# A change to a kernel

A Trainium2 kernel in raw Bass. Each change is traced through the code before it is run; then its result is given, and at the end why.

## The inputs

From the reference program:

~~~python
D_MODEL = 1024
BATCH = 1
SEQ = 1024
DEPTH = 1
MIX_WIDTH = D_MODEL
ATTN_WIDTH = MIX_WIDTH // 2
POOL_WIDTH = MIX_WIDTH - ATTN_WIDTH
HEAD_DIM = 64
N_HEADS = ATTN_WIDTH // HEAD_DIM
POOL_WINDOWS = (2, 4, 8, 16)
N_POOL_GROUPS = len(POOL_WINDOWS)
POOL_GROUP = POOL_WIDTH // N_POOL_GROUPS
D_FF = 4 * D_MODEL
PLE_DIM = 256
Q_BLOCK = 128
LN_EPS = 1e-5
RMS_EPS = 1e-6
DN_ALPHA = float((2 * DEPTH) ** 0.25)
DN_BETA = float((8 * DEPTH) ** -0.25)
PROJ_WIDTH = 3 * ATTN_WIDTH + POOL_WIDTH
_first_inputs = first_inputs
_narrow_inputs = first_inputs
CHUNK = 64
MIX_WIDTH_2 = D_MODEL
CONV_CH = MIX_WIDTH_2 // 2
CONV_WIDTH = 31
CONV_GROUPS = 8
HGRN_WIDTH = MIX_WIDTH_2 - CONV_CH
HGRN_HEADS = 4
HGRN_DK = HGRN_WIDTH // HGRN_HEADS
HGRN_DV = HGRN_WIDTH // HGRN_HEADS
IN_COLS = 2 * CONV_CH + 4 * HGRN_WIDTH
D_FF_2 = 4 * D_MODEL
GN_EPS = 1e-5
_first_inputs_2 = second_inputs
_narrow_inputs_2 = second_inputs
N_MEM = 256
EPS = 1e-6
MLSTM_HEADS = 4
QKV_BLOCK = 4
def setup_inputs(seed=0):
    out = dict(first_inputs(seed))
    for name, value in second_inputs(seed + 1).items():
        if name != "x":
            out[name + "_2"] = value
    for name, value in third_inputs(seed + 2).items():
        if name != "x":
            out[name + "_3"] = value
    return out
def setup_inputs(seed=0):
    import zlib
    import numpy as np
    out = dict(_drawn_inputs(seed))
    spreads = {}
    factors = {'g_norm_3': 2.792, 'conv_b_3': 10.27, 'g_head_3': 5.899, 'g_mem_3': 2.978}
    for name, (base, spread) in spreads.items():
        noise = np.random.default_rng([zlib.crc32(name.encode()), seed]).standard_normal(out[name].shape)
        drawn = base * np.exp(spread * noise) if base else spread * noise
        out[name] = __import__('jax').numpy.asarray(drawn.astype(out[name].dtype))
    for name, factor in factors.items():
        out[name] = (out[name] * factor).astype(out[name].dtype)
    return out
~~~

## The kernel

This version passes the check below. Parts that the changes do not touch are left out, as marked.

~~~python
import numpy as np
import concourse.bass as bass
import concourse.mybir as mybir
F32 = mybir.dt.float32
F32R = mybir.dt.float32r
ALU = mybir.AluOpType
ACT = mybir.ActivationFunctionType
AX = mybir.AxisListType
P = 128
S = 1024
D = 1024
NT = S // P
NK = D // P
HALF = 512
COLS = 512
NBANK = 4
D_FF = 4096
ADA = 6 * D // 8
ALPHA = float(2.0 ** 0.25)
N_HEADS = 8
HEAD_DIM = 64
POOL_WINDOWS = (2, 4, 8, 16)
PLE = 256
LN_EPS = 1e-5
# ... lines 25 to 28 left out
class Link:
    def __init__(self, sem):
        self.sem, self.n = sem, 0
# ... lines 32 to 35 left out
class Weights:
    def __init__(self, nc, sem):
        self.loaded = [sem("weights_loaded_0"), sem("weights_loaded_1")]
        self.mm_done = sem("mm_done")
        self.bank_free = sem("bank_free")
        self.issued = 0
        self.used = 0
        self.outs = 0
        self.ends = []
# ... lines 45 to 55 left out
def chunk(w, c, rows=0):
    return w[rows:rows + D, c * COLS:(c + 1) * COLS].rearrange("(k p) n -> p k n", p=P)
def pe_chunk(pe, m, lhs, rhs, n_out, wait_before=None):
    wt = m.wt
# ... lines 60 to 74 left out
def pe_feature_chunk(pe, m, xT, width=S, **kw):
# ... lines 76 to 79 left out
def pe_token_chunk(pe, m, xT, tiles=NT, **kw):
    pe_chunk(pe, m, lambda w, g, k: xT[:, k, g * P:(g + 1) * P], lambda w, g, k: w[:, k, :], tiles, **kw)
def high_part(m, dve, hi, x):
    return dve.tensor_copy(m.parts(hi), x)
def low_part(m, dve, hi, x):
    return dve.tensor_tensor(m.parts(x), x, m.parts(hi).bitcast(F32), ALU.subtract)
def split_products(m, pe, out, lhs, rhs, first, last):
    pe.matmul(out, m.parts(lhs[0]), m.parts(rhs[0]), start=first, stop=False)
    pe.matmul(out, m.parts(lhs[0]), m.parts(rhs[1]), start=False, stop=False)
    return pe.matmul(out, m.parts(lhs[1]), m.parts(rhs[0]), start=False, stop=last)
# ... lines 90 to 92 left out
def split_weights(dve, m, n, hi):
    dve.wait_ge(m.wt.loaded[n % 2], 16 * (n // 2 + 1))
    split_operand(dve, m, m.wbuf[:, n % 2], hi)
def split_first(dve, m, x, x_high, n, w_high):
    split_operand(dve, m, x[:, :, 0:HALF], x_high[:, :, 0:HALF])
    split_weights(dve, m, n, w_high)
    split_operand(dve, m, x[:, :, HALF:S], x_high[:, :, HALF:S])
def pe_split_chunk(pe, m, x, x_high, w_high, at, feature, first=False, wait_before=None):
    wt = m.wt
    slot = m.wbuf[:, wt.used % 2]
    for g in range(8):
        pe.wait_ge(m.split_done, at - 1 if first and g == 0 else at)
        G = wt.outs
        pe.wait_ge(wt.bank_free, G + 1)
        if wait_before:
            wait_before(g)
        for k in range(NK):
            if feature:
                w = [t[:, k, (g // 2) * P:(g // 2 + 1) * P] for t in (w_high, slot)]
                v = [t[:, k, (g % 2) * HALF:(g % 2 + 1) * HALF] for t in (x_high, x)]
                mm = split_products(m, pe, m.bank[:, G % NBANK, :], w, v, k == 0, k == NK - 1)
            else:
                low = x(k) if callable(x) else x[:, k, :]
                v = [x_high[:, k, g * P:(g + 1) * P], low[:, g * P:(g + 1) * P]]
                mm = split_products(m, pe, m.bank[:, G % NBANK, :], v, [t[:, k, :] for t in (w_high, slot)], k == 0, k == NK - 1)
        mm.then_inc(wt.mm_done, 1)
        wt.outs += 1
    wt.used += 1
def quarter(t, h):
    return t[:, 4 * h:4 * h + 4, :].rearrange("p a (b n) -> p (a b) n", n=COLS)
def ln_stats(dve, m, i, src, link):
    link(dve, dve.bn_stats(m.stats[:, i % 2, 0, :], src[:, 0:HALF]))
# ... lines 125 to 146 stand in the diff
        for g in range(2):
            if i >= 1:
                pe.wait_ge(self.copied, 2 * i + g - 1)
            for k in range(4):
                t = pe.transpose(m.bank[:, 6 + g, k * P:(k + 1) * P],
                                 m.X[:, i, (4 * g + k) * P:(4 * g + k + 1) * P], m.ident)
            t.then_inc(self.turned, 1)
# ... lines 154 to 160 left out
    def scalar_root(self, act, i):
        m = self.m
        mv = m.mv[:, i % 2]
        act.wait_ge(self.var_ready, i + 1)
# ... lines 165 to 177 stand in the diff
        if v is not None:
            sp.dma_start(m.gb[:, at, :], v.partition_broadcast(P)).then_inc(m.gb_in, 16)
            n += 1
    m.gb_count += 16 * n
def pool_steps(m, pool, u, g, w, buf_a, buf_b, diff_ready):
# ... lines 183 to 188 left out
        pool.wait_ge(m.pool_link.sem, m.pool_link.n)
        src, bufs, d = dst, bufs[::-1], 2 * d
    m.pool_link(pool, pool.tensor_tensor(src[:, 0:w], src[:, 0:w], m.poolfix[:, g, 0:w], ALU.mult))
# ... lines 192 to 207 stand in the diff
        @block.sync
        def _(sp):
            for i in range(4, NT):
                sp.dma_start(m.X[:, i, :], a.x0_spill[i]).then_inc(m.x_again, 16)
            load_gb(sp, m, a.ln1_g, a.ln1_b)
            for ap in following:
                wt.load(sp, m.wbuf, ap)
        @block.tensor
        def _(pe):
            def products(c, before=None):
                slot = m.wbuf[:, (n0 + c) % 2]
# ... lines 219 to 236 left out
        def _(dve):
            dve.wait_ge(wt.loaded[(n0 + 1) % 2], 16 * ((n0 + 1) // 2 + 1))
            m.dve_link(dve, high_part(m, dve, w_high[1], m.wbuf[:, (n0 + 1) % 2]))
            low_part(m, dve, w_high[1], m.wbuf[:, (n0 + 1) % 2]).then_inc(ready, 1)
            dve.wait_ge(m.x_again, 16 * NT)
            def add(i, n):
                G = base + NT * n + i
                c = slice(n * COLS, (n + 1) * COLS)
                old = m.R[4][:, 4 + i, c] if i < 4 else m.X[:, i, c]
                dve.wait_ge(wt.mm_done, G + 1)
                dve.scalar_tensor_tensor(m.X[:, i, c], old, ALPHA, m.bank[:, G % NBANK, :], op0=ALU.mult,
# ... lines 248 to 258 stand in the diff
            for i in range(NT):
                if i + 1 < NT:
                    norm.scalar_root(act, i + 1)
# ... lines 262 to 268 stand in the diff
    OUTS = UP + DOWN
    high_ready, x_split, w_split, squared, h_ready, x_back = (m.sem(f"{name}_{x}") for x in (
        "high_ready", "x_split", "w_split", "squared", "h_ready", "x_back"))
    n0, base = wt.used, wt.outs
    assert wt.issued == n0 + 2 and base % NBANK == 0
    slot = [(n0 + c) % 2 for c in range(2)]
    loaded0 = [16 * ((n0 + c) // 2) for c in range(2)]
    wt.plan([UP, DOWN] * parts)
    up_k = w_up.rearrange("(k p) n -> p k n", p=P)
    down_k = w_down.rearrange("(j k p) (h n) -> j p k h n", p=P, k=COLS // P, h=2)
    w_low = [m.wbuf[:, slot[c]] for c in range(2)]
# ... lines 280 to 286 stand in the diff
        ada_k = ada.rearrange("(h k p) (j n) -> j h p k n", p=P, h=2, n=ADA)
        ada_w, ada_sum = m.extra[:, 0:4 * ADA].rearrange("p (k n) -> p k n", n=ADA), m.extra[:, 4 * ADA:5 * ADA]
        a_out, m.mod_in = m.mod_spill, m.sem("ple_mod_in")
        m.mod_rows = m.extra[:, 0:5 * ADA].rearrange("p (j n) -> p j n", n=ADA)
    def h_place(t, g):
        return t[:, g % 4, (g // 4) * HALF:(g // 4 + 1) * HALF]
    with nc.Block() as block:
        @block.sync
        def _(sp):
            def load(c, mm_needed, dst, ap):
                sp.wait_ge(wt.mm_done, mm_needed)
                sp.dma_start(dst, ap).then_inc(wt.loaded[slot[c]], 16)
# ... lines 299 to 337 left out
        def _(pe):
            def part(j, before=None):
# ... lines 340 to 350 left out
                pe.wait_ge(w_split, 2 * j + 2)
                for g in range(DOWN):
# ... lines 353 to 355 left out
                    if g % 8 == 0:
                        pe.wait_ge(h_ready, UP * j + 4 * (g // 8) + 4)
                    pe.wait_ge(wt.bank_free, base + OUTS * j + UP + g + 1)
# ... lines 359 to 371 left out
        def _(dve):
            def split(x, hi, n, done):
                high_part(m, dve, hi, x).then_inc(high_ready, 1)
                dve.wait_ge(high_ready, n + 1)
                low_part(m, dve, hi, x).then_inc(done, 1)
            def split_x(half, n):
                split(m.xT[:, :, half * HALF:(half + 1) * HALF], xh[:, half], n, x_split)
            def split_w(c, j, n):
                dve.wait_ge(wt.loaded[slot[c]], loaded0[c] + 16 * (j + 1))
# ... lines 381 to 388 stand in the diff
            def down(j, g):
                i, n = g // 2, g % 2
# ... lines 391 to 400 stand in the diff
                        split_w(1, j, h0 + 2)
# ... lines 402 to 418 stand in the diff
            if x_spill is not None:
                dve.wait_ge(x_back, 16 * NT)
            for i in range(NT):
                down(j, 2 * i)
# ... lines 423 to 434 stand in the diff
            for g in range(UP):
                square(parts - 1, g)
            tail.scalar(act)
        if ada is not None:
            @block.gpsimd
            def _(pool):
# ... lines 441 to 457 left out
                part(0)
                with pool.Fori(1, parts) as j:
                    part(j)
# ... lines 461 to 472 stand in the diff
        self.norm.tensor_rest(pe)
    def scalar(self, act):
        self.norm.scalar_root(act, 0)
        for i in range(NT):
            if i + 1 < NT:
                self.norm.scalar_root(act, i + 1)
            self.norm.scalar_copy(act, i)
def per_layer_embedding(nc, m, a, following):
    wt = m.wt
    tail = Tail(m, "ln3", "layer norm", m.mod[:, 8:16], m.mod[:, 0:8], at=0)
    x_high, w_high = m.R[3], [quarter(m.R[4], h) for h in range(2)]
    wt.plan([8, 8])
    base = wt.outs
    p_in, turned, copied, ple_done, ple_free, gate_ready, gated = (m.sem(f"ple_{x}") for x in (
# ... lines 487 to 494 left out
    n_col = ADA // P
    with nc.Block() as block:
        @block.sync
# ... lines 498 to 506 stand in the diff
                sp.wait_ge(tail.x_ready, i + 1)
                sp.dma_start(a.x_spill[i], m.X[:, i, :]).then_inc(m.spilled, 16)
        @block.tensor
        def _(pe):
            pe.wait_ge(p_in, 32)
            for k in range(2):
                for half in range(2):
                    n = 2 * k + half
                    if n >= 2:
                        pe.wait_ge(copied, n - 1)
# ... lines 517 to 519 left out
                    t.then_inc(turned, 1)
            pe.wait_ge(copied, 4)
            def ple(n):
                def go(g):
                    q = n * NT + g
                    if q >= 2:
                        pe.wait_ge(ple_free, q - 1)
                    for k in range(2):
                        mm = pe.matmul(m.bank[:, 4 + q % 2, :], p_T[:, k, g * P:(g + 1) * P],
                                       w_ple[:, k, n * COLS:(n + 1) * COLS], start=(k == 0), stop=(k == 1))
                    mm.then_inc(ple_done, 1)
                return go
            def modulation(n):
                j0, j1 = mod_sets[n]
                pe.wait_ge(parts_in, 16 * n + 16)
                for j in range(j0, j1):
                    for i in range(n_col):
                        mm = pe.matmul(m.bank[:, 7, n_col * j + i:n_col * j + i + 1], mod_rows[:, j - j0, i * P:(i + 1) * P],
# ... lines 538 to 556 stand in the diff
                dve.wait_ge(gate_ready, q + 1)
                dve.wait_ge(ple_done, q + 1)
                dve.tensor_tensor(gate[q % 2], gate[q % 2], m.bank[:, 4 + q % 2, :], ALU.mult).then_inc(ple_free, 1)
                dve.wait_ge(ple_free, q + 1)
                m.dve_link(dve, dve.tensor_tensor(x, x, gate[q % 2], ALU.add))
                dve.sem_inc(gated, 1)
            def modulation(n):
                c0, c1 = n_col * mod_sets[n][0], n_col * mod_sets[n][1]
                dve.wait_ge(mod_done, n + 1)
                m.dve_link(dve, dve.tensor_tensor(m.mod[:, c0:c1], m.bank[:, 7, c0:c1], m.cols("b_ada", c0, c1 - c0), ALU.add))
# ... lines 567 to 574 stand in the diff
            for i in range(NT):
                take(1, i)
                tail.vector(dve, i)
        @block.scalar
        def _(act):
            for n in range(4):
                act.wait_ge(turned, n + 1)
                act.activation(p_T[:, n // 2, (n % 2) * HALF:(n % 2 + 1) * HALF], m.bank[:, 6 + n % 2, :],
                               ACT.Copy).then_inc(copied, 1)
            def gate_out(q):
                act.wait_ge(wt.mm_done, base + q + 1)
                if q >= 2:
                    act.wait_ge(gated, q - 1)
                act.activation(gate[q % 2], m.bank[:, (base + q) % NBANK, :], ACT.Sigmoid).then_inc(gate_ready, 1)
                act.wait_ge(gate_ready, q + 1)
                act.sem_inc(wt.bank_free, 1)
# ... lines 591 to 593 left out
class Tail:
    LAG = 3
    def __init__(self, m, name, kind, gain, offset, gate=None, at=1):
        self.m, self.kind, self.gain, self.offset, self.gate = m, kind, gain, offset, gate
        self.stat_ready, self.root_ready, self.x_ready, self.x_root, self.rows_ready, self.turned, self.copied = (
            m.sem(f"{name}_{s}") for s in ("stat_ready", "root_ready", "x_ready", "x_root", "rows_ready", "turned", "copied"))
        self.xh, self.junk = [m.R[4][:, at + b, :] for b in range(2)], [m.R[4][:, at + 2 + b, :] for b in range(2)]
# ... lines 601 to 606 stand in the diff
        mv = m.mv[:, i % 2]
        if self.kind == "layer norm":
            st = m.stats[:, i % 2]
            dve.bn_stats(st[:, 0, :], x[:, 0:HALF]).then_inc(m.dve_link.sem, 1)
            m.dve_link.n += 1
            m.dve_link(dve, dve.bn_stats(st[:, 1, :], x[:, HALF:D]))
            dve.bn_aggr(mv[:, 0:2], st.rearrange("p a b -> p (a b)")).then_inc(self.stat_ready, 1)
            dve.wait_ge(self.root_ready, i + 1)
            m.dve_link(dve, dve.reciprocal(mv[:, 3:4], mv[:, 2:3]))
            m.dve_link(dve, dve.tensor_scalar(x, x, mv[:, 0:1], mv[:, 3:4], ALU.subtract, ALU.mult))
            m.dve_link(dve, dve.tensor_tensor(x, x, m.gb[:, 0, :], ALU.mult))
            dve.tensor_tensor(x, x, m.gb[:, 1, :], ALU.add).then_inc(self.x_ready, 1)
        elif self.kind == "gated rms":
            y = m.Y[:, i, :]
            dve.sem_inc(self.stat_ready, 1)
            dve.wait_ge(self.root_ready, i + 1)
            m.dve_link(dve, dve.reciprocal(mv[:, 3:4], mv[:, 2:3]))
            m.dve_link(dve, dve.scalar_tensor_tensor(y, y, mv[:, 3:4], self.gate, op0=ALU.mult, op1=ALU.mult))
            dve.tensor_tensor(x, x, y, ALU.add).then_inc(self.x_ready, 1)
        else:
            dve.sem_inc(self.x_ready, 1)
        if i >= 1:
            self.rows(dve, i - 1)
        if i == NT - 1:
            self.rows(dve, i)
    def rows(self, dve, i):
        m = self.m
        xr = m.xroot[:, i % 2]
        dve.wait_ge(self.x_root, i + 1)
        if i >= 2:
            dve.wait_ge(self.turned, 2 * i - 2)
        m.dve_link(dve, dve.reciprocal(xr[:, 2:3], xr[:, 1:2]))
        dve.tensor_scalar(self.xh[i % 2], m.X[:, i, :], xr[:, 2:3], None, ALU.mult).then_inc(self.rows_ready, 1)
# ... lines 640 to 659 left out
    def scalar_first(self, act, i):
        m = self.m
        mv = m.mv[:, i % 2]
# ... lines 663 to 668 left out
    def scalar_copy(self, act, i):
        m = self.m
        for k in range(NK):
            if k % 4 == 0:
                act.wait_ge(self.turned, 2 * i + k // 4 + 1)
            ins = act.activation(m.xT[:, k, i * P:(i + 1) * P], m.bank[:, 6 + k // 4, (k % 4) * P:(k % 4 + 1) * P],
                                 ACT.Identity, scale=self.gain[:, k:k + 1],
                                 bias=self.offset[:, k:k + 1] if self.offset is not None else 0.0)
            if k % 4 == 3:
                ins.then_inc(self.copied, 1)
# ... lines 679 to 692 left out
def project_2(nc, m, a, following):
    wt = m.wt
    wt.plan([8] * 6)
    base = wt.outs
# ... lines 697 to 703 stand in the diff
        @block.sync
        def _(sp):
            sp.dma_start(irow, a.b_in_2[4 * HALF:5 * HALF].partition_broadcast(P)).then_inc(irow_in, 16)
            for c in range(wt.issued - wt.used, 6):
# ... lines 708 to 716 left out
        def _(act):
            for n in range(48):
# ... lines 719 to 721 left out
                if c == 4:
                    act.activation(iv[:, o, :], src, ACT.Copy).then_inc(wt.bank_free, 1)
# ... lines 724 to 726 left out
                act.activation(dst, src, func, bias=m.c("b_in_2", 4 * c + o // 2)).then_inc(wt.bank_free, 1)
        @block.gpsimd
        def _(pool):
            for k in range(4):
                pool.wait_ge(wt.bank_free, NBANK + base + 8 + 2 * k + 2)
                pool.tensor_tensor(val[:, k, :], val[:, k, :], gate[:, k, :], ALU.mult).then_inc(gated, 1)
            pool.wait_ge(irow_in, 16)
# ... lines 734 to 762 left out
def group_norm_and_hgrn(nc, m, a):
# ... lines 764 to 791 left out
    with nc.Block() as block:
# ... lines 793 to 878 left out
        def _(act):
# ... lines 880 to 891 left out
            for n in range(8):
                k, half = n // 2, n % 2
                act.wait_ge(s.gn_scaled, n + 1)
                act.activation(cv[:, k, half * HALF:(half + 1) * HALF], gd[k][:, half * HALF:(half + 1) * HALF], ACT.Silu,
                               scale=m.c("gn_gain", k), bias=m.c("gn_bias", k)).then_inc(s.gn_out, 1)
# ... lines 897 to 1055 left out
def mix_out_2(nc, m, a, following):
    wt = m.wt
    tail = Tail(m, "post_mix", "gated rms", m.mod[:, 32:40], m.mod[:, 24:32], gate=m.gb[:, 0, :], at=0)
# ... lines 1059 to 1065 stand in the diff
        def _(sp):
            for ap in following:
                wt.load(sp, m.wbuf, ap)
            for i in range(NT):
                sp.wait_ge(tail.x_ready, i + 1)
                sp.dma_start(a.x_spill[i], m.X[:, i, :]).then_inc(m.spilled, 16)
        @block.tensor
        def _(pe):
            for n in range(16):
                pe.wait_ge(diag_ready, n + 1)
                if n >= 8 and n % 4 == 0:
                    pe.wait_ge(row_out, n // 4 - 1)
                mm = pe.matmul(m.bank[:, 4 + (n // 4) % 2, (n % 4) * P:(n % 4 + 1) * P], m.ones, diag[n % 8],
                               start=True, stop=True)
                if n % 4 == 3:
                    mm.then_inc(row_done, 1)
            pe_split_chunk(pe, m, m.R[2], x_high, w_high[0], m.splits + 3, False, True)
            pe_split_chunk(pe, m, m.R[2], x_high, w_high[1], m.splits + 4, False, wait_before=tail.tensor_before)
            tail.tensor(pe)
        @block.vector
        def _(dve):
            for r, (at, g) in enumerate(((16, "g_post_mix"), (40, "g_post_ffn"))):
                col = m.mod[:, at:at + 8]
                m.dve_link(dve, dve.tensor_tensor(col, col, m.cols(g, 0, 8), ALU.mult))
                for k in range(8):
                    n = 8 * r + k
                    if n >= 8 and n % 4 == 0:
                        dve.wait_ge(row_done, n // 4 - 1)
                    dve.tensor_scalar(diag[n % 8], m.ident, col[:, k:k + 1], None, ALU.mult).then_inc(diag_ready, 1)
# ... lines 1095 to 1114 left out
N_MEM = 256
# ... lines 1116 to 1118 left out
M_HEADS = 4
ROPE_DIM = 16
CHUNKS_3 = {"xm": (0, 1), "zm": (2, 3), "om": (4, 5), "qa": 6, "ka": 7, "va": 8, "za": 9, "qx": 10, "zx": 11}
def project_attention(nc, m, a, following):
    wt = m.wt
# ... lines 1124 to 1129 left out
    tables_in, swapped, turned = m.sem("rope_tables_in"), m.sem("rope_swapped"), m.sem("rope_turned")
    spare = m.extra[:].rearrange("p (k n) -> p k n", n=COLS)
    x_high, w_high = m.X, [quarter(m.R[4], 0), quarter(m.R[3], 0), spare, quarter(m.R[4], 0)]
    n0, split0 = wt.used, m.splits
# ... lines 1134 to 1195 left out
def dilated_attention(nc, m, a, chunks, following):
    wt = m.wt
# ... lines 1198 to 1201 left out
    SB, PT = [T[:, 1, :], T[:, 2, :]], [T[:, 3, :], T[:, 4, :]]
    stage = [T[:, 5, 0:HALF], T[:, 5, HALF:S]]
    o_rows = [m.cst[:, 3 + b, :] for b in range(2)]
    F = Names()
    F.n0, F.base, F.split0 = wt.used, wt.outs, m.splits
# ... lines 1207 to 1215 left out
    F.high = [[spare[:, j, :] for j in range(NK)], rest]
    NG = 8 * len(chunks)
    units = [(2 * p + odd, t) for p in range(A_HEADS // 2) for t in range(NT) for odd in range(2)]
    N = len(units)
    tab, s_done, max_ready, exp_ready, turned, copied, o_done, rows_ready, o_turned, y_ready = (
        m.sem(f"da_{x}") for x in ("table_in", "scores", "max", "exp", "turned", "copied", "out_done", "out_rows",
                                   "out_turned", "out"))
    F.w_high_ready, F.w_split, staged, m.stage_out = (
        m.sem("da_w_high_ready"), m.sem("da_w_split"), m.sem("da_staged"), [m.sem(f"da_stage_out_{b}") for b in range(2)])
    halves = lambda t: 1 if t < 4 else 2
    turns = [sum(halves(t) for _, t in units[:n + 1]) for n in range(N)]
    st = m.da_stat
    with nc.Block() as block:
# ... lines 1229 to 1244 left out
        def _(pe):
            def scores(n):
# ... lines 1247 to 1250 left out
                for lo in range(0, w, HALF):
                    hi = min(w, lo + HALF)
# ... lines 1253 to 1293 left out
        def _(act):
            act.preload_act_table_set("exp_and_others")
            for n in range(N + 1):
# ... lines 1297 to 1301 left out
                if n < NG:
# ... lines 1303 to 1307 left out
                    else:
                        if n >= GATE:
                            ins = act.activation(stage[n % 2], m.bank[:, 6 + n % 2, :], ACT.Tanh, scale=0.5)
                        else:
                            ins = act.activation(stage[n % 2], m.bank[:, 6 + n % 2, :], ACT.Copy)
# ... lines 1313 to 1329 left out
        def _(dve):
# ... lines 1331 to 1341 left out
            def split(c, j):
                low, high = m.wbuf[:, (F.n0 + c) % 2, j, :], F.high[c % 2][j]
# ... lines 1344 to 1349 left out
            def rows(n):
                x = st[:, n % 3]
                if n >= 4 and n % 2 == 0:
                    dve.wait_ge(o_turned, n // 2 - 1)
                dve.wait_ge(exp_ready, n + 1)
                m.dve_link(dve, dve.reciprocal(x[:, 3:4], x[:, 2:3]))
                dve.wait_ge(o_done, n + 1)
                dve.tensor_scalar(o_rows[n // 2 % 2][:, 64 * (n % 2):64 * (n % 2) + 64], m.bank[:, 4, 0:64], x[:, 3:4], None,
                                  ALU.mult).then_inc(rows_ready, 1)
# ... lines 1359 to 1392 left out
def cross_attention(nc, m, a, following):
    wt = m.wt
# ... lines 1395 to 1398 left out
    w_high = [m.extra[:].rearrange("p (k n) -> p k n", n=COLS), quarter(m.R[3], 0)]
# ... lines 1400 to 1404 left out
    SB, PT = [T[:, 6, :], T[:, 7, :]], [T[:, 0, :], T[:, 1, :]]
    xs = m.xa_stat
    rows, turned, copied, s_done, max_ready, exp_ready, p_ready, w_turned, w_copied, o_done = (
        m.sem(f"xa_{x}") for x in ("rows", "turned", "copied", "scores", "max", "exp",
                                   "weights", "w_turned", "w_copied", "out_done"))
    qx_in, zx_in, zx_ready = m.sem("xa_qx_in"), m.sem("xa_zx_in"), m.sem("xa_zx_ready")
    gated, y_split, w_split = m.sem("xa_gated"), m.sem("xa_y_split"), m.sem("xa_w_split")
    scale = 128 ** -0.5
    m.xm_in = m.sem("xa_xm_in")
    n0 = wt.used
# ... lines 1415 to 1419 left out
    with nc.Block() as block:
# ... lines 1421 to 1446 left out
        def _(pe):
# ... lines 1448 to 1468 left out
            def product(g):
# ... lines 1470 to 1477 left out
                for k in range(NK):
                    low = yd[:, k, t] if k < 4 else y[:, k - 4, t]
# ... lines 1480 to 1528 left out
        def _(act):
            for i in range(MEM_T):
                for k in range(NK):
                    if k % 4 == 0:
                        act.wait_ge(turned, 2 * i + k // 4 + 1)
                    ins = act.activation(memT[:, k, i * P:(i + 1) * P], m.bank[:, 6 + k // 4, (k % 4) * P:(k % 4 + 1) * P],
# ... lines 1535 to 1569 left out
            def split_w(c, j):
                at = (n0 + 2 + c) % 2
                if j == 0:
                    dve.wait_ge(wt.loaded[at], 16 * ((n0 + 2 + c) // 2 + 1))
                    if c == 0:
                        dve.wait_ge(copied, 2 * MEM_T)
                ins = split(m.wbuf[:, at, 2 * j:2 * j + 2, :], w_high[c][:, 2 * j:2 * j + 2, :])
                ins.then_inc(w_split if c == 0 else m.split_done, 1)
# ... lines 1578 to 1623 left out
def attention_out(nc, m, a, following):
    wt = m.wt
# ... lines 1626 to 1633 left out
    rows, rows2 = m.gb[:, 0, :], m.gb[:, 1, :]
    Gb = m.extra[:].rearrange("p (h s) -> p h s", s=S)
    gain, decay, ac, em = m.chunk_gain, m.chunk_decay, m.a_cols, m.em_cols
    CW = 4
# ... lines 1638 to 1649 left out
    s.v_ready, s.gates_done, s.spilled = (
        m.sem("ml_v_ready"), m.sem("ml_gates_done"), [m.sem(f"ml_spilled_{b}") for b in range(2)])
    s.sx_ready = m.sem("ml_sx_ready")
    w_high = quarter(m.R[3], 0)
    n0, split0 = wt.used, m.splits
# ... lines 1655 to 1869 left out
def mlstm(nc, m, a, following):
    wt = m.wt
    wt.plan([8] * 2)
    base = wt.outs
    n0, split0 = wt.used, m.splits
# ... lines 1875 to 1879 left out
    w_high = [v[:, :, 0:COLS], m.extra[:].rearrange("p (k n) -> p k n", n=COLS)]
# ... lines 1881 to 1889 left out
    gain, decay = m.chunk_gain, m.chunk_decay
# ... lines 1891 to 1897 left out
    mv = little(2 * M_HEADS * 2, ("p (b h e) -> p b h e", dict(b=2, h=M_HEADS)))
# ... lines 1899 to 1910 left out
    s.av, s.gated, s.upd, s.state = m.sem("mx_av"), m.sem("mx_gated"), m.sem("mx_upd"), m.sem("mx_state")
    s.sx_in, s.z_in = [m.sem(f"mx_sx_in_{b}") for b in range(2)], [m.sem(f"mx_z_in_{b}") for b in range(2)]
    s.var_ready, s.root, s.shifted, s.normed = (
        m.sem("mx_var_ready"), m.sem("mx_root"), m.sem("mx_shifted"), m.sem("mx_normed"))
    s.h_turned, s.headed, s.skipped, s.y_ready = (
        m.sem("mx_h_turned"), m.sem("mx_headed"), m.sem("mx_skipped"), m.sem("mx_y_ready"))
    s.y_high, s.y_split, s.w_high, s.w_split = (
        m.sem("mx_y_high"), m.sem("mx_y_split"), m.sem("mx_w_high"), m.sem("mx_w_split"))
# ... lines 1919 to 1922 left out
    N = len(units)
    NU = N - M_HEADS
    NORM, TURN = 6, 7
# ... lines 1926 to 2110 left out
            def after(n):
                if n >= M_HEADS + 1 and n % M_HEADS == 1:
                    roots(n // M_HEADS - 1)
                if NORM <= n < N + NORM:
                    norm(n - NORM)
                if TURN <= n < N + TURN:
                    head(n - TURN)
                if n >= 14 and n % M_HEADS == 2:
                    y_to_high((n - 14) // M_HEADS)
                if 24 <= n < 28:
                    w_to_high(n - 24)
# ... lines 2122 to 2284 left out
    wt = m.wt
    slot, high = m.wbuf[:, (F.n0 + c) % 2], F.high[c % 2]
# ... lines 2287 to 2303 left out
def embed_attention_1(nc, m, a, following):
    wt = m.wt
    wt.plan([8, 6, 6, 8, 12])
    q, k, v, u, mixT = m.q1, m.k1, m.v1, m.u1, m.mixT
    X, lo, hi = m.R[0], m.R[1], m.R[4]
    rows = m.R[2][:, 0, 0:3 * P].rearrange("p (a n) -> p a n", n=P)
# ... lines 2310 to 2334 left out
    parts = [(n, c) for n, (gi, t, _) in enumerate(units) for c in range(t // 4, -1, -1)]
# ... lines 2336 to 2370 left out
    var_ready, root_ready, rows_ready, turned_x, high_x, low_x = (
        m.sem(f"b1_{x}") for x in ("var_ready", "root_ready", "rows_ready", "x_turned", "x_high", "x_low"))
    w_split = m.sem("b1_w_split")
    s = Names()
    s.z_done, s.capped, s.z_free, s.both_ready = (m.sem(f"a1_{x}") for x in ("z_done", "capped", "z_free", "sigmoids_ready"))
    s.weights, s.turned, s.copied, s.av_done = (m.sem(f"a1_{x}") for x in ("weights", "turned", "copied", "values_done"))
# ... lines 2377 to 2385 left out
    with nc.Block() as block:
# ... lines 2387 to 2533 left out
        def _(act):
            def root(i):
                mv = m.mv[:, i % 2]
                act.wait_ge(var_ready, i + 1)
                act.activation(mv[:, 2:3], mv[:, 1:2], ACT.Sqrt, bias=m.eps_col(LN_EPS)).then_inc(root_ready, 1)
            def high(i):
# ... lines 2540 to 2546 left out
            def project_out(c, g, x):
                tile, half = g // 2, g % 2
                act.wait_ge(wt.mm_done, x + 1)
                act.activation((q, k, u)[tile][:, c, half * HALF:(half + 1) * HALF], m.bank[:, 2 + x % 2, :], ACT.Copy,
                               scale=HEAD_DIM ** -0.5 if tile == 0 else 1.0).then_inc(wt.bank_free, 1)
# ... lines 2552 to 2639 left out
        def _(dve):
# ... lines 2641 to 2650 left out
            def norm(i):
                x = X[:, i, :]
                st, mv = m.stats[:, i % 2], m.mv[:, i % 2]
# ... lines 2654 to 2665 left out
            def low(i):
                for g in range(2):
                    dve.wait_ge(high_x, 2 * i + g + 1)
                    h = hi[:, 4 * g:4 * g + 4, i * P:(i + 1) * P]
                    dve.tensor_tensor(m.parts(lo[:, 4 * g:4 * g + 4, i * P:(i + 1) * P]),
                                      m.bank[:, 6 + g, :].rearrange("p (k n) -> p k n", n=P), m.parts(h).bitcast(F32),
                                      ALU.subtract).then_inc(low_x, 1)
# ... lines 2673 to 2807 left out
def build(nc, a):
    with nc.allow_non_contiguous_dma(reason="weight chunks"):
        def sem(name):
            return nc.alloc_semaphore(name)
# ... lines 2812 to 2814 left out
        m.sem, m.pe = sem, nc.tensor
        m.wt = Weights(nc, sem)
# ... lines 2817 to 2822 left out
        m.parts = lambda ap: bass.AP(split_view[ap.tensor.name], ap.offset, ap.ap)
        m.R = [sb_split(f"region{r}", NK, S) for r in range(5)]
        m.X, m.xT = m.R[0], m.R[1]
        m.wbuf = sb_split("weight_chunks", 2, NK, COLS)
        m.gb = sb_split("gain_offset", 2, D)
        m.cst = sb_split("constants", 7, P)
        m.extra = sb_split("extra", 4 * S)
        m.ident, m.ones, m.cap, m.headmean = (m.cst[:, t, :] for t in (0, 1, 5, 6))
        m.poolfix = sb("pool_fix", 4, 16)
        m.eps = sb("small_numbers", 4)
        m.stats = sb("stats", 2, 2, 6)
        m.mv = sb("mean_var_root", 2, 4)
        m.bank = nc.alloc_psum_tensor("banks", [P, 8, HALF], F32)
        m.gb_in, m.gb_count = sem("gain_offset_in"), 0
        m.dve_link, m.act_link, m.pool_link = Link(sem("vector_link")), Link(sem("scalar_link")), Link(sem("gpsimd_link"))
# ... lines 2838 to 2845 left out
        for group in a.columns:
            rows, r = [], 0
# ... lines 2848 to 2866 left out
        m.split_done, m.splits = sem("split_done"), 0
        m.spilled, m.x_back = sem("x_spilled"), sem("x_back")
        a.x_spill = nc.dram_tensor("x_spill", (NT, P, D), F32, kind="Internal").ap()
        m.cols = lambda name, k, n: m.col[:, where[name] + k:where[name] + k + n]
        m.mod_spill = a.mod_spill
        stages(nc, m, a)
def stages(nc, m, a):
    up1 = [chunk(a.w_up, 0), down_chunk(a.w_down, 0)]
    own = nc.snapshot_sems()
# ... lines 2876 to 2882 stand in the diff
    mix_out_2(nc, m, a, [chunk(a.w_up_2, 0), down_chunk(a.w_down_2, 0)])
    feed_forward(nc, m, a.w_up_2, a.w_down_2, [chunk(a.w_in_3, c) for c in (6, 7)], m.Y,
                 Tail(m, "post_ffn", "gated rms", m.cols("g_norm", 0, 8), None, gate=m.gb[:, 1, :], at=0), "ffn2", m.X,
                 m.spilled, a.x_spill, zero=True)
# ... lines 2887 to 2895 left out
def inputs(t):
    a = Names()
    a.w_in, a.attn_out_g, a.pool_scale = t["w_in"][0], t["attn_out_g"][0], t["pool_scale"][0]
    a.w_out, a.ln1_g, a.ln1_b = t["w_out"][0], t["ln1_g"][0], t["ln1_b"][0]
    a.w_up, a.w_down, a.ln2_g = t["w_up"][0], t["w_down"][0], t["ln2_g"][0]
    a.ln2_b, a.w_ple_gate, a.ln3_g = t["ln2_b"][0], t["w_ple_gate"][0], t["ln3_g"][0]
    a.ln3_b, a.c_2, a.w_ada_2 = t["ln3_b"][0], t["c_2"][0], t["w_ada_2"][0]
# ... lines 2903 to 2905 left out
    a.w_out_2, a.g_post_mix_2, a.g_pre_ffn_2 = t["w_out_2"][0], t["g_post_mix_2"][0], t["g_pre_ffn_2"][0]
    a.w_up_2, a.w_down_2, a.g_post_ffn_2 = t["w_up_2"][0], t["w_down_2"][0], t["g_post_ffn_2"][0]
# ... lines 2908 to 2911 left out
    a.g_mem_3, a.w_mem_kv_3, a.w_out_3 = t["g_mem_3"][0], t["w_mem_kv_3"][0], t["w_out_3"][0]
# ... lines 2913 to 2918 left out
    def rows(v):
        return v.rearrange("(k p) -> k p", p=P)
    a.columns = [
        [("attn_out_g", rows(a.attn_out_g), 4), ("pool_scale", rows(a.pool_scale), 4),
         ("g_pre_mix", rows(a.g_pre_mix_2), 8), ("b_ada", rows(a.b_ada_2), 48), ("c", rows(a.c_2), 8),
         ("g_pre_ffn", rows(a.g_pre_ffn_2), 8), ("lb_logits", a.lb_logits_2.rearrange("l (k p) -> (l k) p", p=P), 8),
         ("g_hgrn_out", rows(a.g_hgrn_out_2), 4), ("gn_gain", rows(a.gn_gain_2), 4), ("gn_bias", rows(a.gn_bias_2), 4),
         ("b_dw", rows(a.b_dw_2), 4), ("b_in_2", rows(a.b_in_2), 24)],
# ... lines 2927 to 2933 stand in the diff
    import numpy as _np
    import concourse.bacc as _bacc
    from concourse import mybir as _mybir
# ... lines 2937 to 2947 left out
~~~

## The check

Each version is built for the chip and then run in the instruction-level simulator with its race detector on. The run must end, and the outputs must be finite and agree with the reference within bounds. A version can fail by a data race, a semaphore race, a deadlock, NaN or inf, wrong values, a read of memory that it has not written, or a refusal by the build. The simulator fills memory that was never written with NaN and refuses most reads of bytes that still belong to an earlier tile. The race detector takes semaphore waits and drains, with what follows from them, as order. Queue order serves between TensorE's matmuls and transposes, except in the row-tile case below; on another engine it does not order a compute instruction's write after an earlier compute instruction's read, whatever the distance. It also counts as data races, when nothing orders them, two engines on one PSUM bank and 32-partition quadrant, reads included; two matmuls from different row tiles of one tiling mode into one bank and quadrant; and two Pool instructions in which different Q7 cores both read or both write the same 16 partitions, the cores being counted from each operand's start partition. A wait on an engine's compute instruction covers its earlier compute instructions. Most reads of SBUF or PSUM bytes last written under another tensor's name are refused, padding included.

## Change 1, to the kernel above

~~~diff
--- before.py
+++ after.py
@@ -125,22 +125,45 @@
     link(dve, dve.bn_stats(m.stats[:, i % 2, 1, :], src[:, HALF:D]))
     return dve.bn_aggr(m.mv[:, i % 2, :], m.stats[:, i % 2])
 class Norm:
-    def __init__(self, m, name, eps, scale_residual=True):
-        self.m, self.eps, self.scale_residual = m, eps, scale_residual
-        self.var_ready, self.root_ready, self.rows_ready, self.turned, self.copied = (
-            m.sem(f"{name}_{s}") for s in ("var_ready", "root_ready", "rows_ready", "turned", "copied"))
-    def vector(self, dve, i):
+    def __init__(self, m, name, eps, gain, offset, hi):
+        self.m, self.eps, self.gain, self.offset, self.hi = m, eps, gain, offset, hi
+        self.var_ready, self.root_ready, self.rows_ready, self.turned, self.copied, self.high = (
+            m.sem(f"{name}_{s}") for s in ("var_ready", "root_ready", "rows_ready", "turned", "copied", "high"))
+    def statistics(self, dve, i):
         m, x = self.m, self.m.X[:, i, :]
         st, mv = m.stats[:, i % 2], m.mv[:, i % 2]
+        m.dve_link.n += 1
         dve.bn_stats(st[:, 0, :], x[:, 0:HALF]).then_inc(m.dve_link.sem, 1)
-        m.dve_link.n += 1
         m.dve_link(dve, dve.bn_stats(st[:, 1, :], x[:, HALF:D]))
         dve.bn_aggr(mv[:, 0:2], st.rearrange("p a b -> p (a b)")).then_inc(self.var_ready, 1)
+    def rows(self, dve, i):
+        m, x = self.m, self.m.X[:, i, :]
+        mv = m.mv[:, i % 2]
         dve.wait_ge(self.root_ready, i + 1)
         m.dve_link(dve, dve.reciprocal(mv[:, 3:4], mv[:, 2:3]))
-        m.dve_link(dve, dve.tensor_scalar(x, x, mv[:, 0:1], mv[:, 3:4], ALU.subtract, ALU.mult))
-        m.dve_link(dve, dve.tensor_tensor(x, x, m.gb[:, 0, :], ALU.mult))
-        dve.tensor_tensor(x, x, m.gb[:, 1, :], ALU.add).then_inc(self.rows_ready, 1)
+        dve.tensor_scalar(x, x, mv[:, 0:1], mv[:, 3:4], ALU.subtract, ALU.mult).then_inc(self.rows_ready, 1)
+    def tile(self, i):
+        return self.m.xT[:, :, i * P:(i + 1) * P]
+    def low(self, dve, i):
+        dve.wait_ge(self.high, i + 1)
+        low_part(self.m, dve, self.hi(i), self.tile(i))
+    LOW_LAG = 4
+    def vector(self, dve, i):
+        self.statistics(dve, i)
+        if i >= 1:
+            self.rows(dve, i - 1)
+        if i >= self.LOW_LAG:
+            self.low(dve, i - self.LOW_LAG)
+        if i == NT - 1:
+            self.rows(dve, i)
+            for n in range(NT - self.LOW_LAG, NT):
+                self.low(dve, n)
+    def residual(self, dve, i):
+        m, x = self.m, self.m.X[:, i, :]
+        if i == 0:
+            dve.wait_ge(m.gb_in, m.gb_count)
+        m.dve_link(dve, dve.scalar_tensor_tensor(x, x, ALPHA, m.gb[:, 0, :], op0=ALU.mult, op1=ALU.mult))
+        m.dve_link(dve, dve.scalar_tensor_tensor(x, m.gb[:, 1, :], ALPHA, x, op0=ALU.mult, op1=ALU.add))
     def tensor(self, pe, i):
         m = self.m
         pe.wait_ge(self.rows_ready, i + 1)
@@ -165,13 +188,15 @@
         act.activation(mv[:, 2:3], mv[:, 1:2], ACT.Sqrt, bias=m.eps_col(self.eps)).then_inc(self.root_ready, 1)
     def scalar_copy(self, act, i):
         m = self.m
-        for g in range(2):
-            act.wait_ge(self.turned, 2 * i + g + 1)
-            act.activation(m.xT[:, 4 * g:4 * g + 4, i * P:(i + 1) * P],
-                           m.bank[:, 6 + g, :].rearrange("p (k n) -> p k n", n=P),
-                           ACT.Copy).then_inc(self.copied, 1)
-        if self.scale_residual:
-            act.activation(m.X[:, i, :], m.X[:, i, :], ACT.Copy, scale=ALPHA)
+        for k in range(NK):
+            if k % 4 == 0:
+                act.wait_ge(self.turned, 2 * i + k // 4 + 1)
+            ins = act.activation(m.xT[:, k, i * P:(i + 1) * P], m.bank[:, 6 + k // 4, (k % 4) * P:(k % 4 + 1) * P],
+                                 ACT.Identity, scale=self.gain[:, k:k + 1], bias=self.offset[:, k:k + 1])
+            if k % 4 == 3:
+                ins.then_inc(self.copied, 1)
+        act.wait_ge(self.copied, 2 * i + 2)
+        act.activation(m.parts(self.hi(i)), self.tile(i), ACT.Copy).then_inc(self.high, 1)
 def load_gb(sp, m, g, b):
     n = 0
     for at, v in ((0, g), (1, b)):
@@ -192,16 +217,26 @@
     m.pool_link(pool, pool.tensor_scalar(src, src, 1.0 / w, None, ALU.mult))
     pool.tensor_tensor(u[:, g, :], src, u[:, g, :], ALU.subtract).then_inc(diff_ready, 1)
     pool.wait_ge(diff_ready, g + 1)
+def split_piece(dve, m, n, hi, j):
+    if j == 0:
+        dve.wait_ge(m.wt.loaded[n % 2], 16 * (n // 2 + 1))
+    x, h = m.wbuf[:, n % 2, 2 * j:2 * j + 2, :], hi[:, 2 * j:2 * j + 2, :]
+    m.dve_link(dve, high_part(m, dve, h, x))
+    low_part(m, dve, h, x)
 def add_product(dve, m, i, n, base):
     x = m.X[:, i, n * COLS:(n + 1) * COLS]
     G = base + i
     dve.wait_ge(m.wt.mm_done, G + 1)
     return dve.tensor_tensor(x, x, m.bank[:, G % NBANK, :], ALU.add)
 def mix_out_1(nc, m, a, following):
-    wt, norm = m.wt, Norm(m, "ln1", LN_EPS)
+    wt = m.wt
+    halves = m.R[3][:].rearrange("p (h a) (b n) -> p h (a b) n", h=2, b=2)
+    norm = Norm(m, "ln1", LN_EPS, m.cols("ln1_g", 0, 8), m.cols("ln1_b", 0, 8),
+                lambda i: halves[:, i // 4, :, (i % 4) * P:(i % 4 + 1) * P])
+    m.norm_1 = norm
     wt.plan([8, 8])
     base = wt.outs
-    x_high, w_high = m.R[1], [quarter(m.R[4], 0), quarter(m.R[3], 0)]
+    x_high, w_high = m.R[1], [quarter(m.R[4], 0), m.extra[:].rearrange("p (k n) -> p k n", n=COLS)]
     n0 = wt.used
     ready = m.sem("mix_out_1_w_split")
     with nc.Block() as block:
@@ -248,11 +283,12 @@
                                          op1=ALU.add).then_inc(wt.bank_free, 1)
             for i in range(NT):
                 add(i, 0)
-            dve.wait_ge(m.gb_in, m.gb_count)
             for i in range(NT):
                 add(i, 1)
                 dve.wait_ge(wt.bank_free, NBANK + base + NT + i + 1)
                 norm.vector(dve, i)
+                if 1 < i < 6:
+                    split_piece(dve, m, n0 + 2, w_high[0], i - 2)
         @block.scalar
         def _(act):
             norm.scalar_root(act, 0)
@@ -262,7 +298,7 @@
                 norm.scalar_copy(act, i)
 def down_chunk(w, j):
     return w[j * COLS:(j + 1) * COLS, :].rearrange("(k p) (h n) -> p k h n", p=P, h=2)
-def feed_forward(nc, m, w_up, w_down, following, acc, tail, name, x_high, spilled=None, x_spill=None, zero=False, ada=None):
+def feed_forward(nc, m, w_up, w_down, following, acc, tail, name, x_high, spilled=None, x_spill=None, zero=False, ada=None, split_before=None):
     wt = m.wt
     parts = D_FF // COLS
     UP, DOWN = 8, 16
@@ -280,7 +316,7 @@
     w_high = [m.R[4][:, 4 * c:4 * c + 4, :].rearrange("p a (b n) -> p (a b) n", n=COLS) for c in range(2)]
     xh = x_high[:].rearrange("p (h a) (b n) -> p h (a b) n", h=2, b=2)
     h_high, h_low = m.R[2][:, 0:4, :], m.R[2][:, 4:8, :]
-    relu_of = [m.gb[:, 0, b * HALF:(b + 1) * HALF] for b in range(2)]
+    relu_of = m.cst[:, 2:6, :].rearrange("p a n -> p (a n)")
     if ada is not None:
         ada_in, ada_done, ada_out = m.sem("ada_in"), m.sem("ada_done"), m.sem("ada_out")
         ada_step = m.sem("ada_step")
@@ -381,8 +417,8 @@
                 split(w_low[c], w_high[c], n, w_split)
             def relu(j, g):
                 dve.wait_ge(wt.mm_done, base + OUTS * j + g + 1)
-                dve.wait_ge(squared, UP * j + g + 1)
-                dve.tensor_scalar(relu_of[g % 2], m.bank[:, g % NBANK, :], 0.0, None, ALU.max).then_inc(wt.bank_free, 1)
+                dve.wait_ge(squared, 2 + UP * j + g)
+                dve.tensor_scalar(relu_of, m.bank[:, g % NBANK, :], 0.0, None, ALU.max).then_inc(wt.bank_free, 1)
             def split_h(j, g, n):
                 dve.wait_ge(squared, 2 + UP * j + g + 1)
                 split(h_place(h_low, g), h_place(h_high, g), n, h_ready)
@@ -391,10 +427,12 @@
                 x = acc[:, i, n * COLS:(n + 1) * COLS]
                 dve.wait_ge(wt.mm_done, base + OUTS * j + UP + g + 1)
                 dve.tensor_tensor(x, x, m.bank[:, g % NBANK, :], ALU.add).then_inc(wt.bank_free, 1)
-            def up_part(j):
+            def up_part(j, after=None):
                 h0 = 3 + 10 * j
                 for g in range(UP):
                     relu(j, g)
+                    if after:
+                        after(g)
                     if g:
                         split_h(j, g - 1, h0 + g - 1 + (g > 2))
                     if g == 2:
@@ -402,17 +440,27 @@
                 split_h(j, UP - 1, h0 + UP)
             if spilled is not None:
                 dve.wait_ge(spilled, 2 * 16 * NT)
-            split_x(0, 0)
-            split_w(0, 0, 1)
-            split_x(1, 2)
+            if split_before:
+                dve.sem_inc(high_ready, 3)
+                dve.sem_inc(x_split, 2)
+                dve.sem_inc(w_split, 1)
+            else:
+                split_x(0, 0)
+                split_w(0, 0, 1)
+                split_x(1, 2)
             if zero:
                 m.dve_link(dve, dve.memset(acc[:], 0.0))
-            with dve.Fori(0, parts - 1) as j:
-                up_part(j)
+            def down_part(j):
                 for g in range(DOWN):
                     down(j, g)
                     if g == 7:
                         split_w(0, j + 1, 3 + 10 * j + 9)
+            if split_before:
+                up_part(0, lambda g: split_before.residual(dve, g))
+                down_part(0)
+            with dve.Fori(1 if split_before else 0, parts - 1) as j:
+                up_part(j)
+                down_part(j)
             j = parts - 1
             up_part(j)
             tail.vector_before(dve)
@@ -423,12 +471,13 @@
                 down(j, 2 * i + 1)
                 dve.wait_ge(wt.bank_free, NBANK + base + OUTS * j + UP + 2 * i + 2)
                 tail.vector(dve, i)
+                tail.vector_after(dve, i)
         @block.scalar
         def _(act):
             act.sem_inc(squared, 2)
             def square(j, g):
                 act.wait_ge(wt.bank_free, NBANK + base + OUTS * j + g + 1)
-                act.activation(h_place(h_low, g), relu_of[g % 2], ACT.Square).then_inc(squared, 1)
+                act.activation(h_place(h_low, g), relu_of, ACT.Square).then_inc(squared, 1)
             with act.Fori(0, parts - 1) as j:
                 for g in range(UP):
                     square(j, g)
@@ -461,12 +510,16 @@
 class NormTail:
     def __init__(self, m, norm, g, b):
         self.m, self.norm, self.g, self.b = m, norm, g, b
+        m.norm_2 = norm
     def sync(self, sp):
         load_gb(sp, self.m, self.g, self.b)
     def vector_before(self, dve):
-        dve.wait_ge(self.m.gb_in, self.m.gb_count)
+        pass
     def vector(self, dve, i):
         self.norm.vector(dve, i)
+    def vector_after(self, dve, i):
+        if 1 < i < 6:
+            split_piece(dve, self.m, self.m.wt.used, quarter(self.m.R[4], 0), i - 2)
     def tensor_before(self, g):
         self.norm.tensor_before(g)
     def tensor(self, pe):
@@ -498,9 +551,10 @@
         def _(sp):
             sp.dma_start(p_rows, a.p[0, 0].rearrange("(i p) n -> p i n", p=P)).then_inc(p_in, 16)
             sp.dma_start(w_ple, a.w_ple[0].rearrange("(k p) n -> p k n", p=P)).then_inc(p_in, 16)
-            load_gb(sp, m, a.ln3_g, a.ln3_b)
             sp.wait_ge(mod_done, 1)
             sp.dma_start(mod_rows[:, 0:3, :], a.mod_spill[5:8].rearrange("j p n -> p j n")).then_inc(parts_in, 16)
+            sp.wait_ge(gated, NT)
+            load_gb(sp, m, a.ln3_g, a.ln3_b)
             for ap in following:
                 wt.load(sp, m.wbuf, ap)
             for i in range(NT):
@@ -538,19 +592,17 @@
                                        m.ones[:, 0:1], start=True, stop=True, skip_group_check=True)
                 mm.then_inc(mod_done, 1)
             modulation(0)
-            pe_split_chunk(pe, m, m.xT, x_high, w_high[0], m.splits + 3, False, True, wait_before=ple(0))
+            pe_split_chunk(pe, m, m.xT, x_high, w_high[0], m.splits, False, wait_before=ple(0))
             modulation(1)
             ple_1 = ple(1)
             def before(g):
                 ple_1(g)
                 tail.tensor_before(g)
-            pe_split_chunk(pe, m, m.xT, x_high, w_high[1], m.splits + 4, False, wait_before=before)
+            pe_split_chunk(pe, m, m.xT, x_high, w_high[1], m.splits + 1, False, wait_before=before)
             tail.tensor(pe)
         @block.vector
         def _(dve):
-            split_first(dve, m, m.xT, x_high, wt.used - 2, w_high[0])
-            split_weights(dve, m, wt.used - 1, w_high[1])
-            m.splits += 4
+            m.splits += 1
             def take(n, i):
                 q = n * NT + i
                 x = m.X[:, i, n * COLS:(n + 1) * COLS]
@@ -567,8 +619,14 @@
                 at, g = ((8, "g_pre_mix"), (32, "g_pre_ffn"))[n]
                 part = m.mod[:, at:at + 8]
                 m.dve_link(dve, dve.scalar_tensor_tensor(part, part, 1.0, m.cols(g, 0, 8), op0=ALU.add, op1=ALU.mult))
+            residual = m.norm_2.residual
+            residual(dve, 0)
+            residual(dve, 1)
+            split_weights(dve, m, wt.used - 1, w_high[1])
             modulation(0)
             for i in range(NT):
+                if i >= 2:
+                    residual(dve, i)
                 take(0, i)
             modulation(1)
             dve.wait_ge(m.gb_in, m.gb_count)
@@ -601,6 +659,8 @@
     def sync(self, sp):
         pass
     def vector_before(self, dve):
+        pass
+    def vector_after(self, dve, i):
         pass
     def vector(self, dve, i):
         m, x = self.m, self.m.X[:, i, :]
@@ -697,7 +757,7 @@
     val, gate = m.R[2][:, 0:4, :], m.R[2][:, 4:8, :]
     q, fl, iv, g = m.R[3][:, 0:4, :], m.R[3][:, 4:8, :], m.i2, m.R[4][:, 4:8, :]
     irow = m.gb[:, 0, 0:HALF]
-    irow_in, val_ready, gated, tap = m.sem("b_i_in"), m.sem("conv_input_parts"), m.sem("conv_input"), m.sem("conv_tap")
+    irow_in, gated, tap = m.sem("b_i_in"), m.sem("conv_input"), m.sem("conv_tap")
     x_high, w_high = m.X, [quarter(m.R[4], (c + 1) % 2) for c in range(5)] + [m.wbuf[:, (wt.used + 4) % 2]]
     n0, split0 = wt.used, m.splits
     with nc.Block() as block:
@@ -1059,7 +1119,7 @@
     x_high, w_high = m.R[1], [quarter(m.R[4], h) for h in range(2)]
     wt.plan([8, 8])
     base = wt.outs
-    diag_ready, row_done, row_out, zeroed = m.sem("gate_diag"), m.sem("gate_row_done"), m.sem("gate_row"), m.sem("y_zeroed")
+    diag_ready, row_done, row_out = m.sem("gate_diag"), m.sem("gate_row_done"), m.sem("gate_row")
     diag = [m.R[4][:, 5, b * P:(b + 1) * P] for b in range(8)]
     with nc.Block() as block:
         @block.sync
@@ -2876,7 +2936,9 @@
     embed_attention_1(nc, m, a, [chunk(a.w_out, c) for c in range(2)])
     mix_out_1(nc, m, a, up1)
     feed_forward(nc, m, a.w_up, a.w_down, [chunk(a.w_ple_gate, c) for c in range(2)], m.X,
-                 NormTail(m, Norm(m, "ln2", LN_EPS), a.ln2_g, a.ln2_b), "ffn1", m.R[3], ada=a.w_ada_2)
+                 NormTail(m, Norm(m, "ln2", LN_EPS, m.cols("ln2_g", 0, 8), m.cols("ln2_b", 0, 8),
+                                  lambda i: m.R[3][:, :, i * P:(i + 1) * P]), a.ln2_g, a.ln2_b),
+                 "ffn1", m.R[3], ada=a.w_ada_2, split_before=m.norm_1)
     per_layer_embedding(nc, m, a, [chunk(a.w_in_2, c) for c in range(2)])
     project_2(nc, m, a, [chunk(a.w_out_2, c) for c in range(2)])
     group_norm_and_hgrn(nc, m, a)
@@ -2927,7 +2989,8 @@
         [("w_dw", a.w_dw_2.rearrange("w (k p) -> (w k) p", p=P), 124)],
         [("conv_w", a.conv_w_3.rearrange("w (k p) -> (w k) p", p=P), 32), ("conv_b", rows(a.conv_b_3), 8),
          ("g_head", rows(a.g_head_3), 8), ("skip", rows(a.skip_3), 8), ("g_norm", rows(a.g_norm_3), 8),
-         ("g_mem", rows(a.g_mem_3), 8), ("g_post_mix", rows(a.g_post_mix_2), 8), ("g_post_ffn", rows(a.g_post_ffn_2), 8)],
+         ("g_mem", rows(a.g_mem_3), 8), ("g_post_mix", rows(a.g_post_mix_2), 8), ("g_post_ffn", rows(a.g_post_ffn_2), 8), ("ln1_g", rows(a.ln1_g), 8), ("ln1_b", rows(a.ln1_b), 8),
+         ("ln2_g", rows(a.ln2_g), 8), ("ln2_b", rows(a.ln2_b), 8)],
     ]
     return a
 def kernel(**arrays_in):
~~~

### Trace

1. Hunks in order.
- `Norm` is split into `statistics`, `rows`, `low`, `residual`, with a new semaphore `high`. Gain and offset become columns applied in `scalar_copy`, which also writes the high part to `hi(i)`.
- `split_piece` is new: it writes wbuf and a w_high quarter in four pieces.
- `mix_out_1`: `w_high[1]` moves from R[3] to `m.extra`, the norm's high part goes to R[3], and the gb wait goes.
- `feed_forward`: `relu_of` moves from gb halves to one buffer `m.cst[:, 2:6]`; new `split_before`; part 0 is peeled on DVE with `residual` in it.
- `NormTail`: `vector_before` is now empty, and `vector_after` splits ple gate weights.
- `per_layer_embedding`: `load_gb` moves behind `sp.wait_ge(gated, NT)`, the splits count becomes +1, and `residual` runs before `take`.
- Unused semaphores are dropped, and columns for ln1 and ln2 are added.

2. Columns. The third group holds 32 + 7·8 = 88 rows, and four more groups of 8 give 120. That stays within 128 partitions.

3. `statistics`. Moving `m.dve_link.n += 1` above the instruction changes only the Python count. The next `m.dve_link(...)` still waits for both bn_stats before `bn_aggr`.
Does `mv[i%2]` get overwritten while `rows(i-2)` still reads it? At i=2, `rows(0)` ran in vector(1). The link wait on the second bn_stats of tile 2 covers earlier DVE instructions, so `bn_aggr` is ordered behind that read.

4. Order between `scalar_copy` and `low`. ACT waits `copied >= 2*i + 2`, its own eight writes, then writes `hi(i)` and increments `high`. DVE waits `high >= i + 1` and subtracts in place. For i=7, `rows(7)` precedes low(4..7), so the transposes of tile 7 are not held up. PSUM banks 6 and 7 are guarded by `copied >= 2*i+g-1`, still two increments a tile.

5. Layout. `halves[:, i//4, :, (i%4)*P...]` has shape [128,8,128] and is the same view as `xh` in feed_forward. For i=5 it gives half 1, columns 128..255, which is right. What occupied R[3] before is in left-out lines.

6. `split_piece` in `mix_out_1`. i=2..5 gives j=0..3, with n = n0+2 and wait 16·((n0+2)//2+1). It writes R[4][:,0:4], whose last PE reader is chunk 0. `add(2, 1)` has already waited for a chunk-1 product, which follows chunk 0 on the PE. The old rows `m.R[4][:, 4 + i, c]` are in another range.

7. Single `relu_of`. relu(j,g) waits `squared >= 2+8j+g`, which with the initial 2 means every earlier square is done. For j=0, g=0 that is 2, met at once; for g=1 it is 3, after square 0. The write is ordered after ACT's read. Whether constants 2..5 (5 is `m.cap`) are read later is in left-out lines.

8. Skipped splits. `sem_inc` of 3, 2 and 1 reproduces what two split_x and one split_w gave. `h0 = 3 + 10*j` still matches for part 0.

9. `residual(dve, 0)` contains `dve.wait_ge(m.gb_in, m.gb_count)`. Which value does `m.gb_count` have when that line is traced? `load_gb` raises it in Python by 16 per row, 32 for a pair. Engine functions are traced in the order of the text: the removed `wt.used - 2` in the vector function needed `pe_split_chunk` to have been traced, and the kept wait for ln3 needs the sync function to have been traced. So the count includes every `load_gb` of the current block's sync function.

10. Apply this to `per_layer_embedding`, where all the lines are printed. Let C be the count before the block. Sync is traced first: `sp.wait_ge(gated, NT)`, then `load_gb(sp, m, a.ln3_g, a.ln3_b)`, so the count becomes C+32. The vector function then traces `residual(dve, 0)`, whose wait is for `gb_in >= C+32`. Only the two ln3 DMAs bring gb_in from C to C+32.
Sync issues them after `gated >= 8`. `gated` is incremented only in `take`, by `dve.sem_inc(gated, 1)`, and the first `take(0, 0)` stands after `residual(dve, 0)` on the same in-order engine. DVE waits for SP's loads while SP waits for DVE's takes.

11. Could something else satisfy gb_in? Earlier loads total exactly C by construction, and `m.gb_in` is incremented nowhere else in the printed lines. The cycle does not open.

12. The same question in `feed_forward` for ffn1. `NormTail.sync` calls `load_gb` for ln2. Its call site is left out, but the former version kept relu values in gb[:,0] in all eight parts while needing ln2_g there at the tail. The load therefore had to follow the last square. Residual(0) in part 0 now waits for a count that includes that load, if it is traced in the sync function as the old wait in `vector_before` required. DVE would stop after relu(0,0): `split_h` never runs, `h_ready` stays short, PE never finishes the down part, and SP never reaches the load. This stop comes even earlier than step 10.

13. Remaining places. In `vector_after`, `wt.used` depends on where feed_forward advances it, which is left out. In per_layer, PE waits `m.splits` for chunk 0 and `m.splits + 1` for chunk 1. The DVE `split_weights` supplies one increment, matching `m.splits += 1`; it stands behind the blocked residual. The dropped `val_ready` and `zeroed` have no printed user.

14. Forecast: the wait on gb_count covers a load that SP issues only after work DVE has not begun, certain from the printed lines in per_layer and very probably already in ffn1. It stops on every schedule, whereas the constants and R[3] questions are only possible faults. The expected failure is a deadlock.

Verdict before the run: it deadlocks (chance of passing: 4 in 100).

### Result

The version deadlocked.

~~~text
DeadlockException: Deadlock detected!
simulate(): machine quiescent with 44 timeline(s) still parked — deadlock:
  core 0 I-24015: parked on SemWait { wait: SyncWait { sync_type: semaphore, id: 102, ant_name: Some("mm_done"), wait_mode: sem_ge_reg, wait_value: None, wait_reg: Some("SP_tmp_4993") }, receive_overhead_ns: 0 }
  core 0 I-5199: parked on SemWait { wait: SyncWait { sync_type: semaphore, id: 103, ant_name: Some("bank_free"), wait_mode: sem_ge_reg, wait_value: None, wait_reg: Some("PE_tmp_5196") }, receive_overhead_ns: 29 }
~~~

## Trying a fix

Steps 9 to 12 found it: `residual` counts the current block's `load_gb`. SP parked on `mm_done` and PE on `bank_free`, both register waits, fit the `feed_forward` loops of step 12. Each `Norm` must keep the count traced with its own load; one record in `vector` serves both.

~~~diff
--- before.py
+++ after.py
@@ -150,4 +150,5 @@
     LOW_LAG = 4
     def vector(self, dve, i):
+        self.gb_needed = self.m.gb_count
         self.statistics(dve, i)
         if i >= 1:
@@ -162,5 +163,5 @@
         m, x = self.m, self.m.X[:, i, :]
         if i == 0:
-            dve.wait_ge(m.gb_in, m.gb_count)
+            dve.wait_ge(m.gb_in, self.gb_needed)
         m.dve_link(dve, dve.scalar_tensor_tensor(x, x, ALPHA, m.gb[:, 0, :], op0=ALU.mult, op1=ALU.mult))
         m.dve_link(dve, dve.scalar_tensor_tensor(x, m.gb[:, 1, :], ALPHA, x, op0=ALU.mult, op1=ALU.add))
~~~

`norm.vector` is traced after its block's sync function, so `gb_needed` ends at the ln1 count for `norm_1` and at the ln2 count for `norm_2`. Neither includes the load that waits for the residuals, so both cycles open. No semaphore or space is added. The risk lies in faults hidden so far: where ln2 is loaded over `m.gb`, reuse of constants 2 to 5, and `wt.used` in `vector_after`, all resting on left-out lines. A pass is more likely. Chance of passing: 77 in 100.

The patched version passed the check.

The pass bears out that the count in the wait of `residual` was the fault: with `gb_needed` in place, neither the cycle in `feed_forward` nor the one in `per_layer_embedding` remains. The patch cures it, adds no order and gives up no part of the change; it was not run on a chip. The try left its doubts about the ln2 load's place, constants 2 to 5 and `wt.used` to left-out lines. No printed line shows another place to mend.

## Why change 1 failed

The rule comes from the code: a wait must not count increments that are issued only after the waiter's own later work. Before the change, each printed wait on `m.gb_count` stood in the block that had loaded those rows, ahead of their first use, so the total held no load that depended on work behind the wait. A chip would hang too, because the awaited DMAs are never issued.

The trace in hindsight. The forecast was right. Step 9 decided it, by asking which value `m.gb_count` has when traced, and step 12 placed it in ffn1. The message names no block, but it fits that place: in the cycle of step 10 SP would be parked on `gated`, not on `mm_done`. Step 12 names `h_ready`, but PE parks earlier, on `bank_free` in the up part: with four banks free at the start and one freed by `relu(0, 0)`, it can issue outputs 0 to 4, if the left-out wait there is like the printed one in the down part. Step 12's placing of the ln2 load rested on left-out sync lines and an inference from the old use of gb; the message supports it. The cycle of step 10 was not reached in the failing run; it rests on the printed lines alone. Step 10 says that all the lines of `per_layer_embedding` are printed, which is false: lines 487 to 494, 517 to 519 and 591 to 593 are left out, but the sync and vector functions, which decide the step, are printed whole. The patched version keeps the `m.cst[:, 2:6]` and R[3] placements, so the doubts in steps 5 and 7 close for the simulator only.

To carry over. When a wait on a running Python total such as `m.gb_count` is added or moved, work out the total at the point where the line is traced, and check that no included load is issued only after the waiter's own later work.
